# A change to a kernel

A Trainium2 kernel in raw Bass. Each change is traced through the code before it is run; then its result is given, and at the end why.

## The inputs

From the reference program:

~~~python
D_MODEL = 1024
BATCH = 1
SEQ = 512
DEPTH = 2
GRID_W = 64
CTX_LEN = 256
CHUNK = 128
A_HEADS = 4
A_HEAD_DIM = 128
A_W = A_HEADS * A_HEAD_DIM
B_GROUPS = 4
B_GROUP_DIM = 128
B_W = B_GROUPS * B_GROUP_DIM
AB_IN = 3 * A_W + 2 * B_W
AB_OUT = A_W + B_W
C_HEADS = 16
C_KV_HEADS = 4
C_GROUP = C_HEADS // C_KV_HEADS
C_HEAD_DIM = 64
C_Q_W = C_HEADS * C_HEAD_DIM
C_KV_W = C_KV_HEADS * C_HEAD_DIM
C_IN = 2 * C_Q_W + 2 * C_KV_W
WINDOW = 128
Q_BLOCK = 128
ROPE_BASE = 10000.0
NORM_EPS = 1e-6
NEG_INF = -1e30
N_EVEN = (DEPTH + 1) // 2
N_ODD = DEPTH // 2
DEPTH_2 = 1
N_META = 16
SSD_HEAD_DIM = 64
SSD_INNER = D_MODEL
SSD_HEADS = SSD_INNER // SSD_HEAD_DIM
SSD_GROUPS = 2
SSD_STATE = 128
SSD_CONV = 4
SB_HEAD_DIM = 64
SB_WIDTH = D_MODEL
SB_HEADS = SB_WIDTH // SB_HEAD_DIM
MIX_WIDTH = SSD_INNER + SB_WIDTH
D_FF = 256 * ((8 * D_MODEL // 3 + 255) // 256)
FFN_CONV = 3
EPS = 1e-6
XBC_WIDTH = SSD_INNER + 2 * SSD_GROUPS * SSD_STATE
OFF_Z = 0
OFF_XBC = OFF_Z + SSD_INNER
def setup_inputs(seed=0):
    out = dict(first_inputs(seed))
    for name, value in second_inputs(seed + 1).items():
        if name != "x":
            out[name + "_2"] = value
    return out
def setup_inputs(seed=0):
    import zlib
    import numpy as np
    out = dict(_drawn_inputs(seed))
    spreads = {}
    factors = {'ctx': 2.9,
     'norm_g': 5.743,
     'v_norm_g': 8.0,
     'spatial_b': 8.0,
     'sink_logit': 8.0,
     'ssd_conv_b_2': 6.845,
     'ffn_conv_b_2': 8.0}
    for name, (base, spread) in spreads.items():
        noise = np.random.default_rng([zlib.crc32(name.encode()), seed]).standard_normal(out[name].shape)
        drawn = base * np.exp(spread * noise) if base else spread * noise
        out[name] = __import__('jax').numpy.asarray(drawn.astype(out[name].dtype))
    for name, factor in factors.items():
        out[name] = (out[name] * factor).astype(out[name].dtype)
    return out
~~~

## The kernel

This version passes the check below. Parts that the changes do not touch are left out, as marked.

~~~python
from contextlib import ExitStack
import numpy as np
import concourse.bass as bass
from concourse import mybir
ALU = mybir.AluOpType
ACT = mybir.ActivationFunctionType
AX = mybir.AxisListType
F32 = mybir.dt.float32
F32R = mybir.dt.float32r
P = 128
D = 1024
KC = D // P
S = 512
CTX = 256
META = 16
SX = S + CTX
# ... lines 17 to 21 left out
CUT = META - 4
# ... lines 23 to 26 left out
NEG = -1e30
FF = 2816
FC = FF // P
AB_IN = 2560
HEAD = 64
# ... lines 32 to 38 left out
ADA_RING = 2
ADA_W = 4 * P
ADA_L0, ADA_L1 = 28, 4
ADA_B0, ADA_B1 = ADA_L0 * P // ADA_W, ADA_L1 * P // ADA_W
# ... lines 43 to 46 left out
DOWN_TAIL = 4
# ... lines 48 to 51 left out
SLAB0, BLOCK0, SLABS, PER = {}, {}, {}, {}
_g = _b = 0
for _name, _n, _per in STREAM:
    SLAB0[_name], BLOCK0[_name], SLABS[_name], PER[_name] = _g, _b, _n, _per
# ... lines 56 to 80 left out
    def wait(self, but=0):
        n = self.n - but
        self.eng.wait_ge(self.sem, n if self.i is None else n + self.i * self.per)
    def begin(self, i, per):
        self.i, self.per, self.at = i, per, self.n
# ... lines 86 to 89 left out
def shape_constants():
    r = np.arange(P)
    ident = np.eye(P)
    tri = (r[:, None] <= r[None, :]) * 1.0
    at_or_after = np.where(r[None, :] >= r[:, None], 0.0, NEG)
    at_or_before = np.where(r[None, :] <= r[:, None], 0.0, NEG)
    before = np.where(r[None, :] < r[:, None], 0.0, NEG)
# ... lines 97 to 120 left out
def two_blocks(nc, x, c, ctx, c_ctx, norm_g, ada_w, ada_b, w_in_ab, v_norm_g, spatial_w, spatial_b,
# ... lines 122 to 126 left out
    with stack:
        cursor = [(nc.sbuf_base + 63) // 64 * 64]
        def at(name, shape, offset, dt=F32):
# ... lines 130 to 143 left out
        ident = sb("ident", [P, P])
        tri = sb("tri", [P, P])
        at_or_after = sb("at_or_after", [P, P])
        at_or_before = sb("at_or_before", [P, P])
        before = sb("before", [P, P])
        before_meta = sb("before_meta", [P, META])
        ones = sb("ones", [P, P])
# ... lines 151 to 173 left out
        ctxT, op_hi, op_lo = plan(("ctxT", [P, KC, CTX]), ("op_hi", [P, KC, SX], F32R),
# ... lines 175 to 200 left out
        ada_acc, = plan(("ada_acc", [P, ADA_B0, 2, ADA_W]), start=(nc.sbuf_usable_end - size([P, ADA_B0, 2, ADA_W])) // 32 * 32)
# ... lines 202 to 208 left out
        q_t, kv_t, g_t, k_st, v_tok, q_st, v_st, p_sb, rot, cos, sin = plan(*att_plan, start=layer0)
        masks, ident_r, pT, recip = plan(("masks", [P, 2, P], F32R), ("ident_r", [P, P], F32R),
# ... lines 211 to 214 left out
        ada_acc1, = plan(("ada_acc1", [P, ADA_B1, 2, ADA_W]), start=layer0 + sum(size(item[1]) for item in att_plan[:11]))
# ... lines 216 to 278 left out
        ps = stack.enter_context(nc.psum_tensor("ps", [P, 8 * 512], F32))
        def bank(b, n=1):
            return ps[:, 512 * b:512 * (b + n)]
        gemm_ps = [bank(0, 2), bank(2, 2)]
        pair_ps = [bank(4, 2), bank(6, 2)]
        def sem(name):
            return stack.enter_context(nc.semaphore(name))
# ... lines 286 to 300 left out
        s_evac = [s["evac0"], s["evac1"]]
# ... lines 302 to 307 left out
        def block_done(name, n):
            return SLAB0[name] + n * PER[name]
        def all_evacuated(eng, name):
            last = BLOCK0[name] + SLABS[name] // PER[name]
            eng.wait_ge(s_evac[0], 1 + (last + 1) // 2)
            eng.wait_ge(s_evac[1], 1 + last // 2)
# ... lines 314 to 317 left out
        SEG_X = [(0, S)]
# ... lines 319 to 335 left out
        NORMS = {
# ... lines 337 to 340 left out
        def norm_sources(name, k):
# ... lines 342 to 345 left out
            src, gain = {"sbn": (ysb[:, k, CUT:T2], "sb_norm"), "post": (mixT[:, k, CUT:T2], "mix_post"),
                         "ffn": (xT[:, k, CUT:T2], "ffn_pre")}[name]
            return [(src, CUT, T3, col(gain, k), None)]
        OPERAND = {"l0": (op_hi, op_lo, 0), "l1": (op_hi, op_lo, 0),
# ... lines 350 to 360 left out
        def att_lat(n):
            lo, hi = max(n - 1, 0), min(n + 1, S // P - 1)
            return lo, hi - lo + 1
        STEPS = [(g, c2, n) for g in range(4) for c2 in range(2) for n in range(S // P)]
# ... lines 365 to 451 left out
        def _(sp):
            for tile, rows in ((0, [(norm_g, "norm_g"), (ada_b, "ada_b"), (c, "c"), (c_ctx, "c_ctx"),
# ... lines 454 to 458 left out
                if tile == 1:
                    sp.dma_start(ident[:, :], consts[:, 0:P]).then_inc(s["consts_in"], 16)
# ... lines 461 to 482 left out
            for name, dst in (("tri", tri), ("at_or_after", at_or_after),
                              ("at_or_before", at_or_before), ("before", before), ("before_meta", before_meta)):
                f = CONST_FIRST[name]
                sp.dma_start(dst[:, :], consts[:, f:f + dst.shape[1]]).then_inc(s["consts_in"], 16)
# ... lines 487 to 491 left out
            for h in range(2):
                sp.dma_start(skip[HEAD * h:HEAD * h + HEAD, :], d_by_half[h].partition_broadcast(HEAD),
                             allow_slow_non_contiguous=True).then_inc(s["consts_in"], 16)
            def cols_of(w):
                return w.rearrange("(k p) n -> p k n", p=P)
            def stream(name, src, begin=0, end=None, beside=None):
                u = 2 if SLABS[name] % 2 == 0 else 1
                g0 = SLAB0[name]
                def load(i, j):
                    if not (isinstance(i, int) and g0 + j + u * i < 2):
                        sp.wait_ge(s["split"], g0 + j - 1 + u * i)
                    sp.dma_start(raw[:, (g0 + j) % 2, :, :], src(i, j)).then_inc(s_raw[(g0 + j) % 2], 16)
# ... lines 504 to 516 left out
            def ada_beside(layer, c0, it0, ring, dma_sems):
                w = ada_w[layer].rearrange("(h k p) n -> p h k n", p=P, k=KH)
                def load(i):
                    for h in range(ADA_RING):
                        sp.wait_ge(s["ada_acc"], ADA_RING * it0 + h + 1 + ADA_RING * i)
# ... lines 522 to 535 left out
            sp.wait_ge(s["ada_sums"], 1)
# ... lines 537 to 548 left out
            for name, dst in (("cos", cos), ("sin", sin)):
                f = CONST_FIRST[name]
                sp.dma_start(dst[:, :], consts[:, f:f + S]).then_inc(s["consts_in"], 16)
# ... lines 552 to 558 left out
            with sp.Fori(0, 4) as i:
                for j in range(6):
                    sp.wait_ge(s["split"], g0 + j - 1 + 6 * i)
# ... lines 562 to 566 left out
            for j, (h, k) in enumerate(MIX_SLABS):
                sp.wait_ge(s["split"], g0 + j - 1)
# ... lines 569 to 571 left out
            with sp.Fori(0, FC) as i:
                for h in range(2):
                    sp.wait_ge(s["split"], g0 + h - 1 + 2 * i)
# ... lines 575 to 579 left out
            for k in DOWN_ORDER:
                g = DOWN_AT[k]
                sp.wait_ge(s["split"], g - 1)
# ... lines 583 to 589 left out
        def _(pool):
            steps = Steps(pool, s["pool_steps"])
            nc.gpsimd.memset(ones[:, :], 1.0).then_inc(s["fill_ready"], 1)
            nc.gpsimd.memset(zeros[:, :], 0.0).then_inc(s["fill_ready"], 1)
            nc.gpsimd.memset(eps[:, :], EPS).then_inc(s["fill_ready"], 1)
            def split(j):
                pool.sem_inc(s["gate"], 1)
                for half in range(2):
                    k = slice(half * KC // 2, (half + 1) * KC // 2)
                    r, hi, lo = raw[:, j, k, :], w_hi[:, j, k, :], w_lo[:, j, k, :]
                    steps(nc.gpsimd.tensor_scalar(hi, r, 1.0, 0.0, ALU.mult, ALU.add))
                    steps.wait()
                    nc.gpsimd.tensor_tensor(lo, r, hi.bitcast(F32), ALU.subtract)\
                      .then_inc(s["split" if half else "split_half"], 1)
            def slab(i, j, before_it):
                pool.wait_ge(s_raw[j], 16 * i + 16)
                if before_it:
                    pool.wait_ge(s["slab_done"], 2 * i + j - 1)
                split(j)
# ... lines 609 to 613 left out
                    steps.end(end - begin)
            def staged(ins):
                steps(ins)
                steps.wait()
            def halves_of(r, hi, lo):
                staged(nc.gpsimd.tensor_scalar(hi, r, 1.0, 0.0, ALU.mult, ALU.add))
                staged(nc.gpsimd.tensor_tensor(lo, r, hi.bitcast(F32), ALU.subtract))
            for j in range(2):
# ... lines 622 to 631 stand in the diff
                halves_of(kv_t[a, g // 2, :], k_st[a, j, 0, :], k_st[a, j, 1, :])
                for part in range(2):
                    staged(nc.gpsimd.tensor_copy(k_st[b, j, part, :], k_st[a, j, part, :]))
                for c2 in range(2):
                    for par in range(2):
                        a, b = slice(HEAD * par, HEAD * par + HEAD), slice(HEAD * (1 - par), HEAD * (2 - par))
                        h = 2 * c2 + par
# ... lines 639 to 645 stand in the diff
            g0z = SLAB0["z"]
            slab_pairs(SLAB0["wo_c"] // 2, g0z // 2)
            for g in range(g0z // 2 * 2, g0 + 1):
                if g >= g0z + 3:
                    pool.wait_ge(s["ssd_operands"], (g - g0z - 3) // 2 + 1)
                slab(g // 2, g % 2, True)
            def gate(k):
                staged(nc.gpsimd.tensor_tensor(gated_rows(k), gated_rows(k), xbc[:, k, PAD:TP], ALU.mult))
                pool.sem_inc(s["gated"], 1)
            def gather_square(k, src, total, done):
                if k == 0:
                    staged(nc.gpsimd.tensor_tensor(total, src, src, ALU.mult))
                else:
                    staged(nc.gpsimd.tensor_tensor(mix_sq[:, 2, :], src, src, ALU.mult))
                    staged(nc.gpsimd.tensor_tensor(total, total, mix_sq[:, 2, :], ALU.add))
                pool.sem_inc(done, 1)
# ... lines 662 to 687 left out
            for k in DOWN_ORDER:
                g, slot = DOWN_AT[k], (last + k) % 2
                pool.wait_ge(s_raw[g % 2], 16 * (g // 2) + 16)
                if k < FC - DOWN_TAIL:
                    pool.wait_ge(s["slab_done"], last + k - 1)
                for half in range(2):
                    f = slice(half * S, (half + 1) * S)
                    r = slabs(raw)[:, g % 2, f]
                    if k < FC - DOWN_TAIL:
                        hi, lo = slabs(w_hi)[:, slot, f], slabs(w_lo)[:, slot, f]
                    else:
                        hi, lo = down_hi[:, k - FC + DOWN_TAIL, f], down_lo[:, k - FC + DOWN_TAIL, f]
                    steps(nc.gpsimd.tensor_scalar(hi, r, 1.0, 0.0, ALU.mult, ALU.add))
                    steps.wait()
                    nc.gpsimd.tensor_tensor(lo, r, hi.bitcast(F32), ALU.subtract)\
                      .then_inc(s["split" if half else "split_half"], 1)
        @block.scalar
        def _(act):
            steps = Steps(act, s["act_steps"])
            def norm_std(name):
                k0, tiles, _, _, _ = NORMS[name]
# ... lines 709 to 725 left out
            def block_squares(name, i, parts, gemm_name=None):
                k0, _, _, sq, _ = NORMS[name]
                for j in range(2):
                    if gemm_name:
                        b = BLOCK0[gemm_name] + j
                        act.wait_ge(s_evac[b % 2], 2 + b // 2 + i)
                    act.wait_ge(s["sq_used"], 8 * k0 + j - 1 + 2 * i)
                    act.sem_inc(s["gate"], 1)
                    for src, c0, n in parts(bass.ds(2 * i + j, 1)):
                        ins = nc.scalar.activation(sq[:, j:j + 1, c0:c0 + n], src, ACT.Square)
# ... lines 736 to 740 left out
            def norm_hi(name, beside=None):
                _, _, _, _, hp = NORMS[name]
                hi, _, c = OPERAND[name]
                for k in range(KC):
                    if beside:
                        beside(k)
                    act.wait_ge(s["hp"], HP0[name] + k + 1)
                    for _, c0, n, _, shift in norm_sources(name, k):
                        if shift is None:
                            ins = nc.scalar.copy(hi[:, c + k, c0:c0 + n], hp[:, k % 3, c0:c0 + n])
                        else:
# ... lines 752 to 759 stand in the diff
                    nc.scalar.activation(dst(0), src(gemm_ps[b0 % 2]), func).then_inc(s_evac[b0 % 2], 1)
                    return
                with act.Fori(0, n // u) as i:
                    for j in range(u):
                        act.wait_ge(s["slab_done"], block_done(name, j + 1) + (late if j == 0 else 0) + u * PER[name] * i)
                        nc.scalar.activation(dst(i * u + j), src(gemm_ps[(b0 + j) % 2]), func)\
                          .then_inc(s_evac[(b0 + j) % 2], 1)
                    if squares:
                        norm, buf = squares
                        for j in range(2):
                            act.wait_ge(s_evac[(b0 + j) % 2], 2 + (b0 + j) // 2 + i)
                        block_squares(norm, i, lambda k: [(buf[:, k, :], 0, T2)])
                if squares:
                    norm_std(squares[0])
            act.sem_inc(s_evac[0], 1)
            act.sem_inc(s_evac[1], 1)
            act.sem_inc(s["ada_acc"], ADA_RING)
            act.sem_inc(s["conv_done"], 2)
            act.sem_inc(s["z_evac"], 1)
            act.sem_inc(s["sb_y"], 1)
            act.wait_ge(s["cols_ready"], 1)
            for k, name in enumerate(("c", "c_ctx")):
                nc.scalar.activation(cond[:, :, k], col(name, 0, KC), ACT.Silu).then_inc(s["cond_ready"], 1)
            act.wait_ge(s["cond_ready"], 3)
            nc.scalar.copy(cond_w[:, :, 0:2], cond[:, :, :]).then_inc(s["cond_ready"], 1)
            def take_rows(j):
                act.wait_ge(s["ada_rows"], j + 1)
                nc.scalar.copy(m_rows[:, j * 4 * P:(j + 1) * 4 * P], ada_rows_at(j)).then_inc(s["rows_taken"], 1)
# ... lines 788 to 805 left out
            def shift_hi(a):
                act.wait_ge(s["mod_ready"], 3 + a)
                nc.scalar.copy(xm_hi[:, 4 * a:4 * a + 4, SX:XM], mod[:, 4 * a:4 * a + 4, :]).then_inc(s["xg_hi"], 1)
# ... lines 809 to 827 left out
            def uv_raw(n):
                b = BLOCK0["uv"] + n
                o = gemm_ps[b % 2]
                act.wait_ge(s["slab_done"], block_done("uv", n + 1))
                nc.scalar.copy(bn[:, 2 * n:2 * n + 2], o[:, SX:XM])
                nc.scalar.copy(zT[:, n, :], o[:, 0:SX]).then_inc(s_evac[b % 2], 1)
# ... lines 834 to 841 left out
            for n in range(UV_EARLY, KC):
                b = BLOCK0["uv"] + n
                act.wait_ge(s["slab_done"], block_done("uv", n + 1))
                nc.scalar.copy(zT[:, n, :], gemm_ps[b % 2][:, 0:SX]).then_inc(s_evac[b % 2], 1)
# ... lines 846 to 857 left out
            def y0_hi(k):
                if k == 4:
                    act.wait_ge(s["slab_done"], SLAB0["wo_ab"])
# ... lines 861 to 864 left out
                nc.scalar.copy(op_hi[:, k, :], y0_chunk(k)).then_inc(s["op_hi"], 1)
# ... lines 866 to 874 left out
            for k in range(KC):
                b = BLOCK0["wo_ab"] + k
                act.wait_ge(s_evac[b % 2], 2 + b // 2)
                if k == 0:
                    nc.scalar.copy(xg_hi[:, :, S:XG], mod[:, 24:24 + KC, :]).then_inc(s["xg_hi"], 1)
# ... lines 880 to 884 left out
            def q_raw(n):
                b = BLOCK0["q"] + n
                o = gemm_ps[b % 2]
                act.wait_ge(s["slab_done"], block_done("q", n + 1))
                nc.scalar.copy(bn[:, n:n + 1], o[:, 512 + S // 2:513 + S // 2])
                nc.scalar.copy(two(q_t[:, n, :]), two(o)[:, :, 0:S // 2]).then_inc(s_evac[b % 2], 1)
            q_raw(0)
            norm_std("l1")
            norm_hi("l1", lambda k: q_raw(1 + Q_RAW.index(k)) if k in Q_RAW else None)
            def narrow(ps_):
                return ps_[:, 0:S].unsqueeze(1)
            for n in range(Q_EARLY, KC):
                b = BLOCK0["q"] + n
# ... lines 898 to 904 stand in the diff
                (g, c2, n), par = STEPS[u // 2], u % 2
                w = att_lat(n)[1] * P
                act.wait_ge(s["nmax"], u + 1)
                if u >= ATT_BUFS:
                    act.wait_ge(s["p_turned"], u - ATT_BUFS + 1)
                slot = u // 2 % 4
                nc.scalar.activation(p_sb[:, u % ATT_BUFS, 0:1 + CTX + w], att_scores(par, w), ACT.Exp,
                                     bias=sm[:, slot, 2 + par:3 + par], scale=ATT_SCALE,
                                     accum_out=sm[:, slot, 4 + par:5 + par]).then_inc(s["exps"], 1)
                head = 4 * g + 2 * c2 + par + 2
                if n == S // P - 1 and head < 16:
                    act.wait_ge(s["exps"], u + 1)
                    sink_column(par, head)
            def copy_turned(u):
                act.wait_ge(s["att_out"], NS + u + 1 - PT_BUFS)
                act.wait_ge(s["p_turned"], u + 1)
                nc.scalar.copy(pT[:, u % PT_BUFS, 0:S], bank(0)).then_inc(s["p_copied"], 1)
# ... lines 922 to 931 stand in the diff
                    copy_turned(2 * st - 2)
                if st < NS:
                    exp_scores(2 * st)
                if st >= 1:
                    copy_turned(2 * st - 1)
                if st >= 7 and st % PER_PAIR == 3:
                    gated_hi((st - 7) // PER_PAIR)
            for k in range((NS - 7) // PER_PAIR + 1, KC):
# ... lines 940 to 943 left out
            for k in range(KC):
                b = BLOCK0["wo_c"] + k
                act.wait_ge(s_evac[b % 2], 2 + b // 2)
                if k == 0:
                    nc.scalar.copy(xp_hi[:, :, 0:META], meta_g[:, :, :]).then_inc(s["xg_hi"], 1)
# ... lines 949 to 960 left out
            def xbc_raw(n):
                b = BLOCK0["xbc"] + n
                act.wait_ge(s["slab_done"], block_done("xbc", n + 1))
                nc.scalar.copy(two(xbc[:, n, PAD:TP]), halves(gemm_ps[b % 2])).then_inc(s_evac[b % 2], 1)
            act.wait_ge(s["meta_hp"], 1)
            nc.scalar.copy(xn_hi[:, :, 0:META], meta_n[:, :, :]).then_inc(s["meta_hi"], 1)
            for k in range(KC):
                act.wait_ge(s["hp"], HP0["pre"] + k + 1)
                nc.scalar.copy(xn_hi[:, k, META:T2], hp2[:, k % 3, META:T2]).then_inc(s["op_hi"], 1)
# ... lines 970 to 973 left out
            nc.scalar.copy(final_rows, FINAL_ROWS).then_inc(s["final_rows"], 1)
# ... lines 975 to 978 left out
            g0, b0 = SLAB0["xbc"], BLOCK0["xbc"]
            def xbc_pair(i):
                for j in range(2):
                    conv_silu(2 * i + j - 2, j)
                    act.wait_ge(s["slab_done"], g0 + j + 1 + 2 * i)
# ... lines 984 to 988 left out
                    nc.scalar.copy(two(xbc[:, bass.ds(2 * i + j, 1), PAD:TP].rearrange("p a n -> p (a n)")),
                                   halves(gemm_ps[(b0 + j) % 2])).then_inc(s_evac[(b0 + j) % 2], 1)
# ... lines 991 to 1006 left out
            nc.scalar.copy(dt_t[0:16, :], xbc[0:16, XC, 0:P]).then_inc(s["chunk_in"], 1)
# ... lines 1008 to 1012 left out
            nc.scalar.copy(xst[0][:, XC - 2:XC, :], xbc[:, XC - 2:XC, 0:P]).then_inc(s["chunk_in"], 1)
            g0z = SLAB0["z"]
            def take_z(n):
                act.wait_ge(s["slab_done"], g0z + n + 1)
                nc.scalar.copy(two(zs[:, n, PAD:TP]), halves(gemm_ps[0])).then_inc(s["z_evac"], 1)
            g0 = SLAB0["sb"]
            def take(m, kind, done):
                act.wait_ge(s["slab_done"], done)
# ... lines 1021 to 1032 left out
            def chunk_in(i, j):
                act.wait_ge(s["ssd_used"], max(j, 1) + 2 * i)
                back = bass.ds(i * 2 * P + j * P, P)
                nc.scalar.copy(xst[j % 2][:, :, :], xbc[:, 0:XC, back]).then_inc(s["chunk_in"], 1)
                nc.scalar.copy(dt_t[0:16, :], xbc[0:16, XC, back]).then_inc(s["chunk_in"], 1)
            def chunk(i, j, more):
                act.wait_ge(s["acs_sums"], j + 1 + 2 * i)
                nc.scalar.copy(acs[:, j % 2, :], bank(2)[:, 0:32]).then_inc(s["acs_in"], 1)
# ... lines 1041 to 1067 left out
            nc.scalar.activation(zs[:, :, PAD:TP], zs[:, :, PAD:TP], ACT.Silu).then_inc(s["z_silu"], 1)
# ... lines 1069 to 1077 left out
            def sb_iteration(i, last):
                for u in range(sb_steps(last)):
# ... lines 1080 to 1093 left out
                    if u in sb_norm(i):
                        j = sb_norm(i)[u]
                        act.wait_ge(s["gated"], sb_norm_chunk(i, j) + 1)
                        act.sem_inc(s["gate"], 1)
                        nc.scalar.activation(ys_hi[:, bass.ds(sb_norm_chunk(i, j), 1), :],
                                             zs[:, bass.ds(sb_norm_chunk(i, j), 1), PAD:TP], ACT.Identity,
                                             scale=cols[:, 0, bass.ds(sb_norm_chunk(i, j) + COL["ssd_norm"], 1)])\
                          .then_inc(s["op_hi"], 1)
# ... lines 1102 to 1116 left out
            def take_mix(k, src):
                nc.scalar.copy(two(mixT[:, k, CUT:T2]), seg3(src)).then_inc(s["mix_a"], 1)
            def take_early(k):
                act.wait_ge(s["slab_done"], g0m + k + 1)
# ... lines 1121 to 1137 left out
            for n, k in enumerate(MIX_ORDER):
                if k >= MIX_EARLY:
                    act.wait_ge(s["slab_done"], g0m + KC + n + 1)
# ... lines 1141 to 1149 left out
            def take_x_tok(k):
                act.wait_ge(s["x_tok_turned"], k + 1)
                nc.scalar.copy(x_tok[:, :, k * P:(k + 1) * P], tok4(X_TOK_PS)).then_inc(s["x_tok_taken"], 1)
            def ffn_hi(k):
                act.wait_ge(s["norm_done"], k + 1)
                nc.scalar.activation(u_hi[:, k, CUT:T2], xT[:, k, CUT:T2], ACT.Identity, scale=col("ffn_pre", k))\
                  .then_inc(s["op_hi"], 1)
# ... lines 1157 to 1169 left out
            g0, b0 = SLAB0["up"], BLOCK0["up"]
# ... lines 1171 to 1187 left out
        def _(dve):
# ... lines 1189 to 1192 left out
            def add_squares(name, k, slot):
                k0, tiles, _, sq, _ = NORMS[name]
# ... lines 1195 to 1210 left out
            def norm_rstd(name):
                k0, tiles, _, _, _ = NORMS[name]
# ... lines 1213 to 1215 left out
            def norm_operand(name):
                _, _, _, _, hp = NORMS[name]
                hi, lo, c = OPERAND[name]
# ... lines 1219 to 1237 left out
            def take_cols(v, src):
                dve.wait_ge(s["vec_turned"], 3 if v else 1)
                r = VEC_ROWS[v]
                nc.vector.tensor_copy(cols[:, v, 0:r], src[:, 0:r]).then_inc(s["cols_ready"], 1)
            nc.vector.memset(cond_w[:, :, :], 0.0).then_inc(s["cond_ready"], 1)
            take_cols(0, bank(0))
            dve.wait_ge(s["consts_in"], 16)
# ... lines 1245 to 1252 left out
            def modulation(n0, n, src):
                steps(nc.vector.tensor_tensor(mod[:, n0:n0 + n, :], src,
                                              col("ada_b", n0, n).unsqueeze(2).to_broadcast([P, n, 2]), ALU.add))
                steps.wait()
            def mod_part(j):
# ... lines 1258 to 1265 left out
                dve.sem_inc(s["mod_ready"], 1)
# ... lines 1267 to 1303 left out
            def ada_products(h, w, acc):
# ... lines 1305 to 1313 left out
                dve.sem_inc(s["ada_acc"], 1)
            steps(nc.vector.memset(hot[:, :], 0.0))
            steps.wait()
            nc.vector.memset(hot[:, 2 * ADA_B0 - 1:2 * ADA_B0], 1.0).then_inc(s["hot_ready"], 1)
# ... lines 1318 to 1323 left out
            for n in range(UV_EARLY):
                b = BLOCK0["uv"] + n
                dve.wait_ge(s_evac[b % 2], 2 + b // 2)
# ... lines 1327 to 1330 left out
            for g in range(4):
                b = BLOCK0["xb"] + g
                dve.wait_ge(s_evac[b % 2], 2 + b // 2)
# ... lines 1334 to 1346 left out
            nc.vector.tensor_copy(ada_acc[0:2 * ADA_B0, ADA_B0 - 1, 0, :], bank(7)[0:2 * ADA_B0, :]).then_inc(s["ada_taken"], 1)
            dve.wait_ge(s["ada_sums"], 1)
# ... lines 1349 to 1355 left out
            dve.sem_inc(s["mod1_ready"], 1)
# ... lines 1357 to 1375 left out
            def y0_lo(k):
                dve.wait_ge(s["op_hi"], OP_DONE["l0"] + Y0_ORDER.index(k) + 1)
# ... lines 1378 to 1406 left out
            for k in range(KC):
                b = BLOCK0["wo_ab"] + k
                dve.wait_ge(s["slab_done"], block_done("wo_ab", k + 1))
                o, gate = gemm_ps[b % 2], mod[:, 2 * KC + k, :]
                nc.vector.scalar_tensor_tensor(lat(k), o[:, 0:S], gate[:, 0:1], lat(k), ALU.mult, ALU.add)
                nc.vector.scalar_tensor_tensor(ctxT[:, k, :], o[:, S:SX], gate[:, 1:2], ctxT[:, k, :], ALU.mult, ALU.add)\
                  .then_inc(s_evac[b % 2], 1)
# ... lines 1414 to 1416 left out
                if k == 0:
                    nc.vector.tensor_tensor(xg_lo[:, :, S:XG], mod[:, 24:24 + KC, :], xg_hi[:, :, S:XG].bitcast(F32),
                                            ALU.subtract).then_inc(s["xg_lo"], 1)
# ... lines 1420 to 1426 left out
            for n in range(Q_EARLY):
                b = BLOCK0["q"] + n
                dve.wait_ge(s_evac[b % 2], 2 + b // 2)
# ... lines 1430 to 1432 left out
            dve.wait_ge(s["ada1_in"], 16 * SLABS["wo_ab"] // 2)
# ... lines 1434 to 1438 left out
            dve.wait_ge(s["consts_in"], 16 * 10)
            all_evacuated(dve, "q")
            with dve.Fori(0, KC) as i:
                steps.begin(i, 5)
                q_k = q_t[:, bass.ds(i, 1), :]
# ... lines 1444 to 1454 left out
            all_evacuated(dve, "kv")
            for k in range(2):
                steps(nc.vector.stream_shuffle(rot[:, 0, :], kv_t[:, k, 0:S], HALF_SWAP))
                steps.wait()
                steps(nc.vector.tensor_tensor(rot[:, 0, :], rot[:, 0, :], sin[:, :], ALU.mult))
                steps(nc.vector.tensor_tensor(rot[:, 1, :], kv_t[:, k, 0:S], cos[:, :], ALU.mult))
                steps.wait()
# ... lines 1462 to 1475 stand in the diff
                dve.wait_ge(s["scores"], u + 1)
                steps(nc.vector.tensor_reduce(sm[:, slot, par:par + 1], att_scores(par, att_lat(n)[1] * P), AX.X, ALU.max))
                steps.wait()
                nc.vector.tensor_scalar(sm[:, slot, 2 + par:3 + par], sm[:, slot, par:par + 1], -ATT_SCALE,
                                        None, ALU.mult).then_inc(s["nmax"], 1)
            def copy_last(u):
                if att_lat(STEPS[u // 2][2])[1] == 3:
# ... lines 1483 to 1485 left out
            def reciprocals(st):
# ... lines 1487 to 1490 left out
                both = sm[:, slot, 6:8].unsqueeze(2).to_broadcast([P, 2, HEAD])
                nc.vector.tensor_tensor(recip[:, slot, :].rearrange("p (a d) -> p a d", a=2), both, both, ALU.max)                  .then_inc(s["recips"], 1)
            def gate(st):
                g_n = g_t[:, st // PER_PAIR, st % PER_PAIR * P:(st % PER_PAIR + 1) * P]
# ... lines 1495 to 1498 left out
                nc.vector.tensor_tensor(g_n, att_out(st), g_n, ALU.mult).then_inc(s["att_gate"], 1)
            def gated_lo(k):
                dve.wait_ge(s["op_hi"], OP_DONE["l1"] + k + 1)
                nc.vector.tensor_tensor(op_lo[:, k, 0:S], g_t[:, k, :], op_hi[:, k, 0:S].bitcast(F32), ALU.subtract)\
                  .then_inc(s["op_ready"], 1)
            for st in range(NS + 2):
                if 1 <= st <= NS:
# ... lines 1506 to 1511 stand in the diff
                if st >= 2:
                    gate(st - 2)
                if 1 <= st <= NS:
                    copy_last(2 * st - 1)
                if st >= 8 and st % PER_PAIR == 0:
                    gated_lo((st - 8) // PER_PAIR)
            for k in range((NS + 1 - 8) // PER_PAIR + 1, KC):
# ... lines 1519 to 1536 left out
            for k in range(KC):
                b = BLOCK0["wo_c"] + k
                dve.wait_ge(s["slab_done"], block_done("wo_c", k + 1))
                nc.vector.scalar_tensor_tensor(lat(k), gemm_ps[b % 2][:, 0:S], mod[:, 24 + 2 * KC + k, 0:1], lat(k),
                                               ALU.mult, ALU.add).then_inc(s_evac[b % 2], 1)
# ... lines 1542 to 1544 left out
                if k == 0:
                    nc.vector.tensor_tensor(xp_lo[:, :, 0:META], meta_g[:, :, :], xp_hi[:, :, 0:META].bitcast(F32),
                                            ALU.subtract).then_inc(s["xg_lo"], 1)
# ... lines 1548 to 1573 left out
            for k in range(KC + 1):
# ... lines 1575 to 1583 left out
                if k >= 1:
                    dve.wait_ge(s["op_hi"], hi0 + k)
# ... lines 1586 to 1599 left out
            b0 = BLOCK0["xbc"]
            for n in range(XBC_EARLY):
                dve.wait_ge(s_evac[(b0 + n) % 2], 2 + (b0 + n) // 2)
# ... lines 1603 to 1605 left out
            def convolve(i, j):
# ... lines 1607 to 1609 left out
                if isinstance(i, int) and i < 2:
                    if i:
                        dve.wait_ge(s["conv_done"], 3 + j)
                        dve.wait_ge(s_evac[(b0 + j) % 2], 2 + (b0 + j) // 2 + i)
# ... lines 1614 to 1616 left out
                else:
                    dve.wait_ge(s["conv_done"], 4 * i + 2 * j - 2)
                    dve.wait_ge(s_evac[(b0 + j) % 2], 2 + (b0 + j) // 2 + i)
# ... lines 1620 to 1634 left out
            dve.sem_inc(s["dt_ready"], 1)
# ... lines 1636 to 1653 left out
            dve.sem_inc(s["ssd_used"], 1)
# ... lines 1655 to 1657 left out
            def chunk_start(i, j):
# ... lines 1659 to 1667 left out
                dve.sem_inc(s["chunk_scaled"], 1)
            def chunk(i, j, more):
# ... lines 1670 to 1675 left out
                for g in range(2):
                    seg_g = seg[:, 8 * g:8 * g + 8, :]
                    dve.wait_ge(s["chunk_e"], 2 * j + g + 1 + 4 * i)
                    nc.vector.tensor_tensor(seg_g, bank(2, 2).rearrange("p (h l) -> p h l", h=8),
                                            acs_t[:, 8 * g:8 * g + 8].unsqueeze(2).to_broadcast([P, 8, P]),
                                            ALU.subtract).then_inc(s["seg_sub"], 1)
# ... lines 1682 to 1688 left out
                dve.sem_inc(s["dec_in"], 1)
# ... lines 1690 to 1700 left out
                dve.sem_inc(s["ssd_operands"], 1)
# ... lines 1702 to 1735 left out
            def sb_iteration(i, last):
                for u in range(sb_steps(last)):
                    if u - 1 in sb_norm(i):
                        j = sb_norm(i)[u - 1]
                        if not isinstance(i, int) or j:
                            dve.wait_ge(s["op_hi"], OP_DONE["pre"] + sb_norm_chunk(i, j) + 1)
# ... lines 1742 to 1801 left out
            def add_normed(name, operand=None):
                _, _, _, _, hp = NORMS[name]
                norm_rstd(name)
                for k in range(KC + 2):
                    if k < KC:
                        src, c0, n, gain, _ = norm_sources(name, k)[0]
# ... lines 1808 to 1836 left out
            g0, b0 = SLAB0["up"], BLOCK0["up"]
# ... lines 1838 to 1886 left out
        def _(pe):
            mm = nc.tensor.matmul
            def sums_end(name):
                k0, tiles, _, sq, _ = NORMS[name]
# ... lines 1891 to 1897 left out
            def sums_rows(name):
                k0, tiles, _, _, _ = NORMS[name]
# ... lines 1900 to 1904 left out
            def products(o, hi, lo, w_h, w_l, kn, k0, segs, first, last, slab_end=True, ready=None, rest=None, each=None,
                         of="op_ready", order=None):
                for at_, k in enumerate(order or range(kn)):
# ... lines 1908 to 1918 left out
                    if each is not None:
                        if z and slab_end:
                            ins.then_inc(s["slab_done"], 1)
                        each(k0 + k)
                if slab_end and each is None:
                    ins.then_inc(s["slab_done"], 1)
            def gemm(name, hi, lo, segs, ready=None, cuts=((0, KC),), beside=None, odd_segs=None, each=None):
                per, g0, b0 = PER[name], SLAB0[name], BLOCK0[name]
                n = SLABS[name] // per
                u = 2 if n % 2 == 0 else 1
                def body(i, ready=None):
                    for jb in range(u):
                        b = b0 + jb
                        pe.wait_ge(s_evac[b % 2], 1 + b // 2 + (i if u == 2 else 0))
                        for h, (k0, kn) in enumerate(cuts):
                            j = jb * per + h
                            slot = (g0 + j) % 2
                            pe.wait_ge(s["split_half"], g0 + j + 1 + u * per * i)
                            products(gemm_ps[b % 2], hi, lo, w_hi[:, slot, :, :], w_lo[:, slot, :, :], kn, k0,
                                     odd_segs if odd_segs and jb else segs,
                                     h == 0, h == per - 1, ready=ready if jb == 0 else None,
                                     rest=g0 + j + 1 + u * per * i,
                                     each=each if ready and jb == 0 else None)
                body(0, ready)
                if beside:
                    beside()
                if n > u:
                    with pe.Fori(1, n // u) as i:
                        body(i)
            def keep_busy(o, n):
                for _ in range(n):
                    mm(o[:, 0:P], zeros[:, :], zeros[:, :], start=True, stop=True)
            def turn_cols(v, o):
                r = VEC_ROWS[v]
                nc.tensor.transpose(o[:, 0:r], vec_in[0:r, v, :], ident[0:r, 0:r]).then_inc(s["vec_turned"], 1)
            pe.wait_ge(s["vec_in"], 16 * 9)
            pe.wait_ge(s["consts_in"], 16)
# ... lines 1956 to 1994 left out
            def slab_of(name, n, hi, lo, segs, k0=0, k1=KC, ready=None, of="op_ready", mark=True, order=None):
                b, g = BLOCK0[name] + n, SLAB0[name] + n
                if k0 == 0:
                    pe.wait_ge(s_evac[b % 2], 1 + b // 2)
                pe.wait_ge(s["split"] if k0 else s["split_half"], g + 1)
# ... lines 2000 to 2024 left out
            def modulation_rows(b0, b1):
                for b in range(b0, b1):
                    pe.wait_ge(s["ada_acc"], ADA_RING + ADA_RING * (b + 1))
# ... lines 2028 to 2033 left out
            def modulation_sums():
# ... lines 2035 to 2039 left out
                ins.then_inc(s["ada_sums"], 1)
# ... lines 2041 to 2120 left out
            for n in range(1, KC):
                slab_of("wo_ab", n, op_hi, op_lo, SEG_XC)
            def q_slab(n):
                b, g = BLOCK0["q"] + n, SLAB0["q"] + n
                pe.wait_ge(s_evac[b % 2], 1 + b // 2)
                pe.wait_ge(s["split_half"], g + 1)
                return gemm_ps[b % 2], w_hi[:, g % 2, :, :], w_lo[:, g % 2, :, :], g + 1
            def q_early(n, k0=0, k1=KC):
                o, w_h, w_l, split = q_slab(n)
                if k0:
                    pe.wait_ge(s["split"], split)
                products(o, xg_hi, xg_lo, w_h[:, k0:k1, :], w_l[:, k0:k1, :], k1 - k0, k0, SEG_XG, k0 == 0, k1 == KC,
                         k1 == KC, ready=11 if n == 0 else None, rest=split, of="xg_lo")
            q_early(0)
            sums_end("l1")
            q_early(1, 0, KC // 2)
            sums_rows("l1")
            q_early(1, KC // 2)
            for n in range(2, Q_EARLY):
                q_early(n)
            for n in range(Q_EARLY, KC):
                o, w_h, w_l, split = q_slab(n)
                products(o, op_hi, op_lo, w_h, w_l, KC, 0, SEG_X, True, True,
# ... lines 2144 to 2164 stand in the diff
                if n == 0:
                    pe.wait_ge(s["att_in"], 3 * g + 2 * c2 + 1)
                    pe.wait_ge(s["sink_col"], 2 * (u // 2 // PER_PAIR) + par + 1)
                if u >= 2:
                    pe.wait_ge(s["exps"], u - 1)
                sc = pair_ps[par]
                q_u = q_st[:, j, 2 * c2 + par, n * P:(n + 1) * P]
                for o, k0, k1 in ((sc[:, CTX:S], S, SX), (sc[:, S:S + nb * P], lo * P, (lo + nb) * P)):
                    mm(o, q_u, k_st[:, j, 0, k0:k1], start=True, stop=False)
                    if k1 < SX and n > 0:
                        mm(sc[:, S:S + P], ident_r[:, :], masks[:, 0, :], start=False, stop=False,
                           skip_group_check=True)
                    if k1 < SX and n < S // P - 1:
                        mm(o[:, (nb - 1) * P:nb * P], ident_r[:, :], masks[:, 1, :], start=False, stop=False,
                           skip_group_check=True)
                    ins = mm(o, q_u, k_st[:, j, 1, k0:k1], start=False, stop=True)
                ins.then_inc(s["scores"], 1)
            def turn_probs(u):
                nb = att_lat(STEPS[u // 2][2])[1] + CTX // P
# ... lines 2184 to 2188 left out
                for b in range(nb):
                    ins = nc.tensor.transpose(bank(0, 2)[:, b * P:(b + 1) * P],
                                              p_sb[:, u % ATT_BUFS, 1 + b * P:1 + (b + 1) * P], ident[:, :])
                ins.then_inc(s["p_turned"], 1)
            def sum_rows(st):
# ... lines 2194 to 2196 left out
                nc.tensor.transpose(att_rows(st), recip[:, st % 4, :], ident[:, :]).then_inc(s["att_rows"], 1)
            def values(st):
                g, c2, n = STEPS[st]
                lo, nb = att_lat(n)
                tiles = [S // P, S // P + 1] + list(range(lo, lo + nb))
                last = len(tiles) - 1
                pe.wait_ge(s["att_in"], 3 * g + 2)
                pe.wait_ge(s["p_copied"], 2 * st + 2)
                if att_lasts(2 * st + 2):
                    pe.wait_ge(s["p_last"], att_lasts(2 * st + 2))
                for b in range(last + 1):
                    for par in range(2):
                        ins = mm(att_out(st)[HEAD * par:HEAD * par + HEAD, :], v_st[:, g % 2, tiles[b], :],
                                 pT[:, (2 * st + par) % PT_BUFS, b * P:(b + 1) * P], start=(b == 0), stop=(b == last))
                        if b == last:
                            ins.then_inc(s["att_out"], 1)
# ... lines 2213 to 2219 stand in the diff
                    turn_probs(2 * st - 2)
                if st >= 2:
                    values(st - 2)
                if 1 <= st <= NS:
                    turn_probs(2 * st - 1)
                if st < NS:
                    score(2 * st + 1)
                if 1 <= st <= NS:
                    sum_rows(st - 1)
            gemm("wo_c", op_hi, op_lo, SEG_X, ready=OP_DONE["l1"])
            def xbc_slab(g, hi, lo, k0=0, k1=KC, ready=None, of="op_ready"):
                b = BLOCK0["dt"] + g
                g += SLAB0["dt"]
                pe.wait_ge(s_evac[b % 2], 1 + b // 2)
                pe.wait_ge(s["split"] if k0 else s["split_half"], g + 1)
                products(gemm_ps[b % 2], hi, lo, w_hi[:, g % 2, k0:k1, :], w_lo[:, g % 2, k0:k1, :], k1 - k0, k0, SEG_2,
                         k0 == 0, k1 == KC, k1 == KC, ready=ready, rest=g + 1, of=of)
# ... lines 2237 to 2265 left out
            def z_chunks(t, j, k0, k1):
                for k in range(k0, k1):
                    if k == 0:
                        pe.wait_ge(s["split"], g0z + j + 1 + 2 * t)
# ... lines 2270 to 2273 left out
            def first_chunks(g, k0, k1):
                for k in range(k0, k1):
                    if k == 0:
                        pe.wait_ge(s["split"], SLAB0["sb"] + 3 + g + 1)
# ... lines 2278 to 2287 left out
            def chunk(i, j, more):
# ... lines 2289 to 2291 left out
                mm(bank(2)[:, H:2 * H], ones[:, :], adt[:, :], start=True, stop=True).then_inc(s["acs_sums"], 1)
# ... lines 2293 to 2298 left out
                def beside(k0, k1):
# ... lines 2300 to 2346 left out
            def sb_chunk(i, g, k):
                if k == 0:
                    pe.wait_ge(s["split"], g0 + 3 + g + 1 + 6 * i)
# ... lines 2350 to 2354 left out
            def sb_scores(i, u):
# ... lines 2356 to 2365 left out
                if blk == 0:
                    pe.sem_inc(s["gate"], 1)
# ... lines 2368 to 2379 left out
            def mix_products(n, k0, k1):
                h, k = MIX_SLABS[n]
                o = mix_early_ps(n) if n < MIX_EARLY else mix_ps(k)
                if k0 == 0:
                    pe.wait_ge(s["split"], g0m + n + 1)
                hi, lo = ((ys_hi, ys_lo), (xn_hi, xn_lo))[h]
# ... lines 2386 to 2400 left out
            def sb_iteration(i, last):
                first = isinstance(i, int) and i == 0
                chunk = 0 if first else -4
                for u in range(sb_steps(last)):
# ... lines 2405 to 2428 left out
                    if sb_live(i, u - 1):
# ... lines 2430 to 2432 left out
                        if blk == 0:
                            pe.sem_inc(s["gate"], 1)
# ... lines 2435 to 2510 left out
            def ffn_sums(k):
                k0, _, _, sq, _ = NORMS["ffn"]
# ... lines 2513 to 2590 left out
~~~

## The check

Each version is built for the chip and then run in the instruction-level simulator with its race detector on. The run must end, and the outputs must be finite and agree with the reference within bounds. A version can fail by a data race, a semaphore race, a deadlock, NaN or inf, wrong values, a read of memory that it has not written, or a refusal by the build. The simulator fills memory that was never written with NaN and refuses most reads of bytes that still belong to an earlier tile.

## Change 1, to the kernel above

~~~diff
--- before.py
+++ after.py
@@ -622,10 +622,8 @@
                 slab(0, j, False)
             slab_pairs(1, SLAB0["wo_c"] // 2)
             pool.wait_ge(s["rope_ready"], 1)
-            pool.wait_ge(s["consts_in"], 16 * 10)
-            for r, copy in ((at_or_after, masks[:, 0, :]), (at_or_before, masks[:, 1, :]), (ident, ident_r[:, :])):
-                staged(nc.gpsimd.tensor_scalar(copy, r[:, :], 1.0, 0.0, ALU.mult, ALU.add))
-            for g in range(4):
+            pool.wait_ge(s["att_in"], 3)
+            for g in range(1, 4):
                 pool.wait_ge(s["att_out"], NS // 2 * (g + 1))
                 j = g % 2
                 a, b = slice(HEAD * j, HEAD * j + HEAD), slice(HEAD * (1 - j), HEAD * (2 - j))
@@ -639,7 +637,6 @@
                         halves_of(q_t[a, 2 * g + c2, :], q_st[a, j, h, :], q_st[b, j, h, :])
                     pool.sem_inc(s["att_in"], 1)
                     if c2 == 0:
-                        pool.wait_ge(s["vtok_ready"], 1)
                         staged(nc.gpsimd.tensor_copy(v_st[:, j, :, :], v_tok[:, :, HEAD * g:HEAD * g + HEAD]))
                         pool.sem_inc(s["att_in"], 1)
             g0 = SLAB0["sb"]
@@ -752,8 +749,8 @@
                             ins = nc.scalar.activation(hi[:, c + k, c0:c0 + n], hp[:, k % 3, c0:c0 + n],
                                                        ACT.Identity, bias=shift)
                     ins.then_inc(s["op_hi"], 1)
-            def evacuate(name, dst, src, func, squares=None, late=0):
-                n, b0 = SLABS[name] // PER[name], BLOCK0[name]
+            def evacuate(name, dst, src, func, squares=None, late=0, rest=0):
+                n, b0 = SLABS[name] // PER[name] - rest, BLOCK0[name]
                 u = 2 if n % 2 == 0 else 1
                 if n == 1:
                     act.wait_ge(s["slab_done"], block_done(name, 1))
@@ -898,7 +895,7 @@
                 act.wait_ge(s["slab_done"], block_done("q", n + 1))
                 nc.scalar.copy(q_t[:, n, :], gemm_ps[b % 2][:, 0:S]).then_inc(s_evac[b % 2], 1)
             evacuate("kv", lambda b: kv_t[:, bass.ds(b, 1), :], wide, ACT.Copy)
-            evacuate("gc", lambda b: g_t[:, bass.ds(b, 1), :], narrow, ACT.Silu)
+            evacuate("gc", lambda b: g_t[:, bass.ds(b, 1), :], narrow, ACT.Silu, rest=2)
             def sink_column(par, head):
                 nc.scalar.copy(att_scores(par, 0)[:, 0:1], sink_raw[:, head:head + 1]).then_inc(s["sink_col"], 1)
             def exp_scores(u):
@@ -922,10 +919,16 @@
             def gated_hi(k):
                 act.wait_ge(s["att_gate"], PER_PAIR * (k + 1))
                 nc.scalar.copy(op_hi[:, k, 0:S], g_t[:, k, :]).then_inc(s["op_hi"], 1)
+            def gate_block(n):
+                b = BLOCK0["gc"] + n
+                act.wait_ge(s["slab_done"], block_done("gc", n + 1))
+                nc.scalar.activation(g_t[:, n, :], gemm_ps[b % 2][:, 0:S], ACT.Silu).then_inc(s_evac[b % 2], 1)
+            gate_block(KC - 2)
             act.wait_ge(s["sink_ready"], 1)
             act.wait_ge(s["vtok_ready"], 1)
             for par in range(2):
                 sink_column(par, par)
+            gate_block(KC - 1)
             for st in range(NS + 1):
                 if st >= 1:
                     exp_scores(2 * st - 1)
@@ -1462,14 +1465,33 @@
                 steps(nc.vector.tensor_tensor(kv_t[:, k, 0:S], rot[:, 0, :], rot[:, 1, :], ALU.add))
                 steps.wait()
             dve.sem_inc(s["rope_ready"], 1)
-            dve.wait_ge(s["vtok_turned"], 1)
-            steps(nc.vector.tensor_copy(v_tok[:, :, :],
-                                        bank(4, 3).rearrange("p (t n) -> p t n", t=SX // P)))
+            def first_halves(r, *copies):
+                for hi, _ in copies:
+                    steps(nc.vector.tensor_scalar(hi, r, 1.0, 0.0, ALU.mult, ALU.add))
+                steps.wait()
+                for hi, lo in copies:
+                    steps(nc.vector.tensor_tensor(lo, r, hi.bitcast(F32), ALU.subtract))
+            for r, copy in ((at_or_after, masks[:, 0, :]), (at_or_before, masks[:, 1, :]), (ident, ident_r[:, :])):
+                steps(nc.vector.tensor_scalar(copy, r[:, :], 1.0, 0.0, ALU.mult, ALU.add))
+            low, high = slice(0, HEAD), slice(HEAD, P)
+            first_halves(kv_t[low, 0, :], (k_st[low, 0, 0, :], k_st[low, 0, 1, :]))
             steps.wait()
-            dve.sem_inc(s["vtok_ready"], 1)
-            dve.wait_ge(s["ada_sums"], 2)
-            modulation(2 * KC + ADA_L0, ADA_L1, bank(7)[:, 0:2 * ADA_L1].rearrange("p (n c) -> p n c", c=2))
-            dve.sem_inc(s["vtok_ready"], 1)
+            for part in range(2):
+                steps(nc.vector.tensor_copy(k_st[high, 0, part, :], k_st[low, 0, part, :]))
+            for c2 in range(2):
+                for a, b, h in ((low, high, 2 * c2), (high, low, 2 * c2 + 1)):
+                    first_halves(q_t[a, c2, :], (q_st[a, 0, h, :], q_st[b, 0, h, :]))
+                steps.wait()
+                dve.sem_inc(s["att_in"], 1)
+                if c2 == 0:
+                    dve.wait_ge(s["vtok_turned"], 1)
+                    steps(nc.vector.tensor_copy(v_tok[:, :, :],
+                                                bank(4, 3).rearrange("p (t n) -> p t n", t=SX // P)))
+                    steps.wait()
+                    dve.sem_inc(s["vtok_ready"], 1)
+                    steps(nc.vector.tensor_copy(v_st[:, 0, :, :], v_tok[:, :, 0:HEAD]))
+                    steps.wait()
+                    dve.sem_inc(s["att_in"], 1)
             all_evacuated(dve, "gc")
             def most_negative(u):
                 (_, _, n), par, slot = STEPS[u // 2], u % 2, u // 2 % 4
@@ -1506,6 +1528,9 @@
                     most_negative(2 * st - 1)
                 if st < NS:
                     most_negative(2 * st)
+                if st == 1:
+                    dve.wait_ge(s["ada_sums"], 2)
+                    modulation(2 * KC + ADA_L0, ADA_L1, bank(3)[:, 0:2 * ADA_L1].rearrange("p (n c) -> p n c", c=2))
                 if 1 <= st <= NS:
                     copy_last(2 * st - 2)
                     reciprocals(st - 1)
@@ -2144,21 +2169,22 @@
                          ready=OP_DONE["y0"] if n == Q_EARLY else None, rest=split)
             pe.sem_inc(s["att_out"], NS)
             gemm("kv", op_hi, op_lo, SEG_XC)
-            gemm("gc", op_hi, op_lo, SEG_X)
-            all_evacuated(pe, "kv")
-            pe.wait_ge(s["ada_acc"], ADA_RING + ADA_RING * (ADA_B0 + ADA_B1))
-            for t in range(SX // P):
-                for k in range(2):
-                    a = 4 * 512 + t * CTX + k * P
-                    ins = nc.tensor.transpose(ps[:, a:a + P], kv_t[:, 2 + k, t * P:(t + 1) * P], ident[:, :])
-            ins.then_inc(s["vtok_turned"], 1)
-            for a in range(ADA_L1):
-                for c_ in range(2):
-                    ins = mm(bank(7)[:, 2 * a + c_:2 * a + c_ + 1], ada_acc1[:, 0, c_, a * P:(a + 1) * P], ones[:, 0:1],
-                             start=True, stop=True)
-            ins.then_inc(s["ada_sums"], 1)
-            pe.wait_ge(s["vtok_ready"], 2)
-            all_evacuated(pe, "gc")
+            def turn_values():
+                all_evacuated(pe, "kv")
+                pe.wait_ge(s["ada_acc"], ADA_RING + ADA_RING * (ADA_B0 + ADA_B1))
+                for t in range(SX // P):
+                    for k in range(2):
+                        a = 4 * 512 + t * CTX + k * P
+                        ins = nc.tensor.transpose(ps[:, a:a + P], kv_t[:, 2 + k, t * P:(t + 1) * P], ident[:, :])
+                ins.then_inc(s["vtok_turned"], 1)
+            def modulation_sums1():
+                for a in range(ADA_L1):
+                    for c_ in range(2):
+                        ins = mm(bank(3)[:, 2 * a + c_:2 * a + c_ + 1], ada_acc1[:, 0, c_, a * P:(a + 1) * P], ones[:, 0:1],
+                                 start=True, stop=True)
+                ins.then_inc(s["ada_sums"], 1)
+            gemm("gc", op_hi, op_lo, SEG_X, beside=turn_values)
+            pe.wait_ge(s["vtok_ready"], 1)
             def score(u):
                 (g, c2, n), par = STEPS[u // 2], u % 2
                 j, (lo, nb) = g % 2, att_lat(n)
@@ -2213,7 +2239,7 @@
             for st in range(NS + 2):
                 if st == 1:
                     all_evacuated(pe, "gc")
-                    keep_busy(bank(0), 6)
+                    modulation_sums1()
                 if st < NS:
                     score(2 * st)
                 if 1 <= st <= NS:
~~~

### Trace

1. The hunks, in order.
- Pool: loses the `masks`/`ident_r` copies, the `consts_in` wait and group 0; gains `wait_ge(att_in, 3)`; loop is g = 1..3.
- Pool: loses `wait_ge(vtok_ready, 1)` before the `v_st` copy.
- ACT `evacuate`: new `rest`, lowering n.
- ACT: "gc" is evacuated with `rest=2`.
- ACT: `gate_block(6)` before the sink columns (`pair_ps`), `gate_block(7)` after them; `g_t`, `s_evac`.
- DVE: writes `masks`, `ident_r`, `k_st[:,0]`, `q_st[:,0]`, `v_tok`, `v_st[:,0]`; `att_in` +3, `vtok_ready` +1; `modulation` leaves.
- DVE: `modulation` at st == 1, reading bank 3.
- PE: V transposes (banks 4-6) run beside "gc"; sums move from bank 7 to bank 3; waits `vtok_ready` 1; one `all_evacuated(pe, "gc")` goes.
- PE: at st == 1 `modulation_sums1()` replaces `keep_busy`.

2. Does `att_in` keep its numbering? DVE gives 1 (c2=0 q), 2 (`v_st`), 3 (c2=1 q), each after `steps.wait()`. Pool starts only at 3 and gives 4-6, 7-9, 10-12. `score` waits `3*g + 2*c2 + 1`: 1, 3, 4, 6, up to 12; `values` waits `3*g + 2`: 2, 5, 8, 11. Pool's wait orders its increments after DVE's, so each value has one meaning.

3. The dropped pool wait on `vtok_ready`. DVE increments `att_in` to 2 after the `v_tok` copy and its `steps.wait()`, so `att_in >= 3` covers `v_tok`. `at_or_after`, `at_or_before` and `ident` are now read by DVE, which passes `dve.wait_ge(s["consts_in"], 16 * 10)` earlier, the same value pool used. PE reads `masks` and `ident_r` after `att_in >= 1`, which follows a `steps.wait()` covering the three copies.

4. DVE operands. `first_halves(kv_t[low,0], ...)`: both inputs of the subtract start at partition 0. For q with a = high, `q_t[high]` and `q_st[high]` both start at 64 and the output starts at 0, a legal quadrant start. The Trainium skill, "VectorE: DVE Perf Modes", names the hazard as two SBUF inputs in different quadrants; here they always share one. `k_st[high] <- k_st[low]` follows `steps.wait()`. Each subtract follows the wait on its `hi`. `q_t` after rope is covered by the loop's five counted steps and later waits. Outputs of 64 partitions shifted by 64 are plain dim-0 slices.

5. Do `masks`/`ident_r` get written too early? They are planned at line 210 with the start left out. Before, pool wrote them after `rope_ready`; DVE now writes them right after incrementing `rope_ready`, the same point or slightly earlier than pool, which also had "gc" slabs to split. `k_st`, `q_st`, `v_st` are separate entries of `att_plan`; they too are now written while "gc" products may still run, reading `op_hi`/`op_lo`. Whether those overlap is decided by lines left out; `op_hi` is written again during attention while `q_st` is live, so they cannot share bytes.

6. `turn_values` inside `gemm("gc")`. It runs after `body(0)`, blocks 0 and 1, in banks 0-3. It waits for the "kv" evacuation, which ACT does before "gc", and on `ada_acc`, which DVE gives in its rope section (lines 1433-1454 mostly left out), dependent on `ada1_in` and "q", not on "gc". The transposes fill offsets 2048 to 2048 + 5*256 + 256 = 3584, banks 4-6. Earlier users of those banks are the "l1" norm sums, read by ACT, and rows, last read by DVE, both before DVE gives the `ada_acc` increments that `turn_values` waits for. No cycle: DVE waits on `vtok_turned`, which needs nothing later from DVE.

7. ACT counts. KC = 8 blocks, rest=2 gives n = 6, u = 2, three trips, blocks 0-5. `gate_block(6)` and `gate_block(7)` use b % 2 as the loop would, so `s_evac` totals are unchanged. The sink copies write `pair_ps` after `vtok_ready >= 1`, i.e. after DVE has read banks 4-6. Bank 7 is no longer in use here, so PE's wait for 1 suffices.

8. The removed `all_evacuated(pe, "gc")`. `score(0)` and `score(1)` write banks 4-7 only, while ACT may still read `gemm_ps` in banks 0-3 for block 7: different banks. `turn_probs` (banks 0-1), `sum_rows` and `values` start at st >= 1, after the remaining `all_evacuated` at st == 1. PE reads `sink_col`-guarded banks after ACT's copies complete. ACT's `gate_block(7)` needs only `slab_done`, given before any score, so nothing blocks.

9. Bank 3, writes against "gc". `modulation_sums1` follows `all_evacuated(pe, "gc")` directly; `gemm_ps[1]` is banks 2-3 and is free. `ada_acc1` is covered by the `ada_acc` wait in `turn_values`. `ada_acc1` begins after the first eleven `att_plan` items. Does it share bytes with `masks`, `ident_r`, `pT`, `recip`? The second plan at line 210 plausibly starts there too; its start is left out. Previously pool wrote `masks` after `rope_ready` with no wait on `ada_sums`, so `masks` and `ident_r` cannot overlap `ada_acc1`. For `pT`: ACT's first write follows `p_turned >= 1`, from `turn_probs(0)`, issued after the sums on PE. The Trainium skill, "PSUM — Partial Sum Buffer", states matmuls start and complete in program order, so the sums have read `ada_acc1` by then. `recip` is written after DVE's `ada_sums >= 2` wait.

10. Bank 3 against attention. Banks 0-1 hold the turned probabilities, 4-7 the scores, so `att_out` and `att_rows` lie in banks 2-3; their definitions are left out. DVE reads bank 3 at st == 1 in `modulation`, ending in `steps.wait()`, before `copy_last(0)` and `reciprocals(0)`. PE's `sum_rows(0)` transposes `recip` slot 0, which must wait for `recips`, incremented after the modulation completes. `values(0)` at st == 2 is issued after `sum_rows(0)` on PE. Both later writers of banks 2-3 therefore follow DVE's read. ACT's `copy_turned` reads bank 0 only.

11. Deadlock at st == 1 on DVE? It waits `ada_sums >= 2` after `most_negative(1)` and `most_negative(2)`. PE issues the sums before `score(2)`, needing only the "gc" evacuation. `score(2)` needs `exps >= 1`, which ACT gives after `gate_block(7)` and `nmax >= 1`. `score(1)` precedes all this. The chain runs.

12. Readers of the late `mod` rows 44-47: the "wo_c" gates `mod[:, 24 + 2*KC + k]`, rows 40-47, read by DVE after the loop and after `steps.wait()`. ACT's read of `mod[:, 24:32]` is untouched. Pool's g = 1 writes slot 1 after `att_out >= NS`, met by PE's early increment; g = 2 reuses slot 0 after `att_out >= 48`, when the 16 `values` increments of g = 0 are in.

13. No fault follows from the printed lines. The riskiest new access is DVE's read of bank 3 during attention, closed by `ada_sums >= 2` before it and by the `steps.wait()` ahead of `reciprocals(0)`. Residual risk lies in the unseen placement of `att_out`, `att_rows` and the second plan's tiles. The forecast is a pass.

Verdict before the run: it passes the check (chance of passing: 66 in 100).

### Result

The version failed with a data race.

~~~text
RaceCondition: Serialization hazard (Pool instruction with Q7 core 4 reading SBUF partitions 64-79 then Pool instruction with Q7 core 0 reading SBUF partitions 64-79): the earlier instruction is Pool instruction #200 and engine Pool is only synchronized with Pool instructions through #199 when the current instruction issues; two Q7 cores both reading, or both writing, the same 16 SBUF partitions at the same time can corrupt data and hang the Pool engine (seen on trn2 hardware). Make the Pool engine wait for the earlier instruction's completion before it issues the current one.
Earlier instruction:
I-823 :  PL TensorTensor wait:S[s_pool_steps]>=R[Pool_tmp_820] out=[dt.float32r@w_lo_51_set+1536:[[2048, 128], [1, 512]]] in=[dt.float32@raw_49_set+1536:[[2048, 128], [1, 512]], dt.float32@w_hi_50_set+1536:[[2048, 128], [1, 512]]] op=AluOpType.subtract  update:S[s_split]++1
Current instruction:
I-829 :  PL TensorScalarPtr wait:S[s_att_out]>=32 out=[dt.float32r@k_st_109_set+198144:[[3072, 64], [1, 768]]] in=[dt.float32@kv_t_107_set+196608:[[3072, 64], [1, 768]], 1, 0] op0=AluOpType.mult reverse0=False op1=AluOpType.add reverse1=False apply_transpose=False is_tensor_scalar_addr=False is_scalar_tensor_tensor=False is_tensor_tensor_scan=False negate_second_output=False  update:S[s_pool_steps]++1
~~~

## Trying a fix

The earlier instruction is Pool's last weight subtract, I-823. It covers 128 partitions from partition 0, so core 4 reads 64-79. In `split` its only increment goes to `s["split"]`, which Pool never waits for there; `steps.wait()` covers the `tensor_scalar` before it. The current one, I-829, is the first half of `halves_of(kv_t[a, ...])` for g = 1. With j = 1, `a` is partitions 64 to 127, so core 0 reads 64-79. Its waits on `rope_ready`, `att_in` and `att_out` >= 32 cover other engines' work. Before the change, the staged mask copies ran from partition 0, each core behind its own subtract, and their waits closed the gap; g = 0 came next. Moving both to DVE set the fault off. Pool must wait for its last split: slabs 0 to `SLAB0["wo_c"] // 2 * 2 - 1` give one increment each. Waiting once, before the loop, leaves the slab pairs unchanged. The printed group body is staged throughout.

~~~diff
--- before.py
+++ after.py
@@ -624,4 +624,5 @@
             pool.wait_ge(s["rope_ready"], 1)
             pool.wait_ge(s["att_in"], 3)
+            pool.wait_ge(s["split"], SLAB0["wo_c"] // 2 * 2)
             for g in range(1, 4):
                 pool.wait_ge(s["att_out"], NS // 2 * (g + 1))
~~~

The count is reached only when the last subtract before the loop has completed, and later increments of `split` come from Pool after this wait, so it neither blocks nor races. PE's waits for slab g at g + 1 support the numbering. The risk left is a fault that the first one hid: the unseen placement of `att_out`, `att_rows` and the second plan's tiles, or bank 3 shared with attention. Chance of passing: 83 in 100.

The patched version passed the check.

The run confirms that waiting for the count of `split` closes the reported hazard. It shows no second fault, but the patched version was not run on a chip. The count rests on the body of `slab_pairs`, part of which is left out; the pass bears it out, since a count too high would block Pool and one too low would leave the last subtract uncovered. The patch cures the fault. It gives up only the overlap of Pool's last split with the start of g = 1 on other cores, and keeps the whole change. The wait could equally stand directly after `slab_pairs(1, SLAB0["wo_c"] // 2)`.

## Why change 1 failed

The message gives the rule that decides the case: two Q7 cores must not both read, or both write, the same 16 partitions at once, even in different tensors. The Trainium skill, "GPSIMD Engine Reference", adds that consecutive Pool instructions are no barrier between cores. Before the change, the awaited copies and g = 0 stood between the two accesses. On trn2 such overlap has been seen to corrupt data and hang the engine; whether the cores meet depends on timing.

The trace in hindsight. No step looked at Pool's own neighbours after the removal. Step 3, "The dropped pool wait on `vtok_ready`", dealt with the named semaphores that left Pool but missed the `steps.wait()` calls inside the removed `staged` copies and those of g = 0. Step 12 reached the group of the failing instruction, "Pool's g = 1 writes slot 1 after `att_out >= NS`, met by PE's early increment", and checked only slot reuse. It did not ask what orders that group after the preceding slab split.

The printed code shows that nothing does: `pe.sem_inc(s["att_out"], NS)` precedes "kv", and `att_in >= 3` comes from DVE, which does not wait for the last slab. Step 13's "No fault follows from the printed lines" is therefore false, and bank 3 was not the riskiest place. Step 8's "PE reads `sink_col`-guarded banks" is also false as worded: `score` writes matmul results into `sc` and reads nothing from it, though the order by `sink_col` stands. The counts in steps 2, 6, 7 and 12 hold.

To carry over. When Pool instructions are removed or moved to another engine, find the Pool instructions that come to follow one another with no wait between them. If an operand of the later one starts at a different partition from an operand of the earlier one (64 after 0), and different cores would so both read, or both write, the same 16 partitions, check that a wait of Pool covers the earlier one's completion, even when they share no tensor.
